# A change to a kernel

A Trainium2 kernel in Tile. Each change is traced through the code before it is run; then its result is given, and at the end why.

## The inputs

From the reference program:

~~~python
D_MODEL = 1024
BATCH = 1
SEQ = 1024
DEPTH = 1
DEC_BATCH = 8
DEC_SEQ = 4
PAST_LEN = 8192
PAGE_SIZE = 128
RET_HEADS = 4
RET_DK = D_MODEL // 8
RET_DV = 2 * RET_DK
RET_QK = RET_HEADS * RET_DK
RET_V = RET_HEADS * RET_DV
RET_CHUNK = 128
ROPE_BASE = 10000.0
SG_GROUPS = 4
SG_GW = D_MODEL // 8
SG_W = SG_GROUPS * SG_GW
SG_CHUNK = 128
X_HEADS = 4
X_DH = D_MODEL // 8
X_W = X_HEADS * X_DH
MEM_LEN = 256
N_BRANCH = 3
D_FF = 2816
CONV_W = 3
EPS = 1e-6
IN_WIDTHS = (RET_QK, RET_QK, RET_V, RET_V, SG_W, SG_W, X_W, N_BRANCH * D_MODEL)
IN_COLS = sum(IN_WIDTHS)
kernel_name = "retention_sgu_memxattn_convffn_step"
F32 = jnp.float32
_first_inputs = setup_inputs
_narrow_inputs = setup_inputs
~~~

The reference program's inputs, by name, type and shape:

~~~text
x_prompt: float32 [1, 1024, 1024]
x_sample: float32 [8, 4, 1024]
mem_prompt: float32 [1, 256, 1024]
state_ret: float32 [1, 8, 4, 128, 256]
state_conv: float32 [1, 8, 2, 5632]
cache_mem_k: float32 [1, 8, 256, 4, 128]
cache_mem_v: float32 [1, 8, 256, 4, 128]
norm_mix_g: float32 [1, 1024]
w_in: float32 [1, 1024, 7680]
b_gate: float32 [1, 3072]
ret_gn_g: float32 [1, 4, 256]
sg_ln_g: float32 [1, 512]
sg_ws: float32 [1, 4, 128, 128]
sg_bs: float32 [1, 4, 128]
mem_norm_g: float32 [1, 1024]
w_mem_kv: float32 [1, 1024, 1024]
w_br_ret: float32 [1, 1024, 1024]
w_br_sg: float32 [1, 512, 1024]
w_br_x: float32 [1, 512, 1024]
w_o: float32 [1, 1024, 1024]
norm_ffn_g: float32 [1, 1024]
w_up: float32 [1, 1024, 5632]
conv_w: float32 [1, 3, 5632]
conv_b: float32 [1, 5632]
w_down: float32 [1, 2816, 1024]
norm_final_g: float32 [1024]
~~~

## The kernel

This version passes the check below. Parts that the changes do not touch are left out, as marked.

~~~python
from collections import deque
from contextlib import ExitStack
import concourse.bass as bass
import concourse.tile as tile
from concourse import mybir
from concourse._compat import with_exitstack
F32 = mybir.dt.float32
F32R = mybir.dt.float32r
AF = mybir.ActivationFunctionType
ALU = mybir.AluOpType
AX = mybir.AxisListType
P = 128
D = 1024
TP = 1024
NSAMP = 32
T = TP + NSAMP
CH = ((0, 384), (384, 384), (768, 288))
H = 4
DK = 128
DV = 256
MEM = 256
NUP = 44
NFF = 22
EPS = 1e-6
NSLOT = 40
# ... lines 26 to 39 stand in the diff
    o += [("gc", 0), ("gc", 1)]
    o += [("bs", j) for j in range(4)]
    for m in range(8):
        if m < 6:
            o += [("gc", m + 2)]
        if m % 2 == 0:
            o += [("bx", m // 2)]
    o += [("ga", m) for m in range(8)]
    o += [("br", m) for m in range(8)]
    o += [("wo", m) for m in range(8)]
# ... lines 50 to 60 left out
SLABS = slab_order()
@with_exitstack
def step_kernel(ctx: ExitStack, tc: tile.TileContext, xT, memT, wslab, cst, ident_d, rope, vec, sgc, sgm, sgs,
                sret, kc, vc, hist, yT, sretp, cstate, ckT, cv, srets, sgv):
    nc = tc.nc
    cp = ctx.enter_context(tc.tile_pool(name="cp", bufs=1))
    wp = ctx.enter_context(tc.tile_pool(name="wp", bufs=1))
    sp = ctx.enter_context(tc.tile_pool(name="sp", bufs=1))
    app = ctx.enter_context(tc.tile_pool(name="app", bufs=2, space=bass.MemoryType.PSUM))
    pctx = ctx.enter_context(ExitStack())
    mpp = pctx.enter_context(tc.tile_pool(name="mpp", bufs=2, space=bass.MemoryType.PSUM))
    dp = ctx.enter_context(tc.tile_pool(name="dp", bufs=1, space=bass.MemoryType.DRAM))
    def slot(name, dt=F32, shape=None):
        return sp.tile(shape or [P, T], dt, tag="S", name=name, bufs=NSLOT)
    def small(name, shape, bufs=2):
        return cp.tile(shape, F32, tag=name, name=name, bufs=bufs)
    def mp():
        return mpp.tile([P, 3, 512], F32, tag="mp", name="mp")
    def ap():
        return app.tile([P, 512], F32, tag="ap", name="ap")
    def dma(out, in_):
        nc.sync.dma_start(out=out, in_=in_)
    def mm(out, l, r, start=True, stop=True):
        nc.tensor.matmul(out=out, lhsT=l, rhs=r, start=start, stop=stop)
    def act(out, in_, func=AF.Identity, scale=1.0, bias=0.0, **kw):
        nc.scalar.activation(out=out, in_=in_, func=func, scale=scale, bias=bias, **kw)
    def vtt(out, a, b, op):
        nc.vector.tensor_tensor(out=out, in0=a, in1=b, op=op)
    def ptt(out, a, b, op):
        nc.gpsimd.tensor_tensor(out=out, in0=a, in1=b, op=op)
    def stt(out, a, s, b, op0, op1):
        nc.vector.scalar_tensor_tensor(out=out, in0=a, scalar=s, in1=b, op0=op0, op1=op1)
    def f(t):
        return t.bitcast(F32)
# ... lines 95 to 98 left out
    raws, hil, wst = {}, {}, {"d": 0, "p": 0, "live": 0}
    def w_dma():
        i = wst["d"]
        if i < len(SLABS) and i - wst["p"] < 2:
            t = wp.tile([P, 1024], F32, tag="wr", name="wr", bufs=2)
            dma(t, wslab[i])
            raws[i] = t
            wst["d"] += 1
    def w_prep():
        i = wst["p"]
# ... lines 109 to 132 stand in the diff
    def step():
        while gens:
            try:
                next(gens[0])
                return True
            except StopIteration:
                gens.popleft()
        return False
    wait = []
    def later(n, fn):
        wait.append([n, fn])
    def hook(w=1.0):
        for e in wait:
            e[0] -= 1
        while wait and wait[0][0] <= 0:
            wait.pop(0)[1]()
        rate[1] += rate[0] * w
        while rate[1] >= 1.0:
            rate[1] -= 1.0
            step()
    def drain():
        while step():
            pass
    def fm(key, ops, kbase=0, free=True, corder=False):
        hi, lo = w_get(key)
        hv = hi.rearrange("p (k c) -> p k c", c=P)
        lv = lo.rearrange("p (k c) -> p k c", c=P)
        ps = mp()
        n = len(ops)
        if corder:
            w_ahead()
            for c, (c0, w) in enumerate(CH):
                for k in range(n):
                    rh, rl = ops[k]
                    for i, (a, r) in enumerate(((hv, rh), (hv, rl), (lv, rh))):
                        mm(ps[:, c, 0:w], a[:, kbase + k, :], r[:, c0:c0 + w],
                           start=(k == 0 and i == 0), stop=(k == n - 1 and i == 2))
                    hook(1.0 / 3)
        else:
            for k in range(n):
                rh, rl = ops[k]
                for i, (a, r) in enumerate(((hv, rh), (hv, rl), (lv, rh))):
                    for c, (c0, w) in enumerate(CH):
                        mm(ps[:, c, 0:w], a[:, kbase + k, :], r[:, c0:c0 + w],
                           start=(k == 0 and i == 0), stop=(k == n - 1 and i == 2))
                if k == 0 or k == 3:
                    w_ahead()
                hook()
        if free:
            w_free(key)
        return ps
    def tm(keys, ops, evac):
        ws = [w_get(k) for k in keys]
        wv = [(a.rearrange("p (k c) -> p k c", c=256), b.rearrange("p (k c) -> p k c", c=256)) for a, b in ws]
        for t in range(9):
            if t % 3 == 0:
                ps = mp()
            M = P if t < 8 else NSAMP
            o = ps[0:M, t % 3, 0:256]
            for k in range(8):
                wh, wl = wv[k // 4]
                ah, al = ops[k]
                sl = slice(t * P, t * P + M)
                mm(o, ah[:, sl], wh[:, k % 4, :], start=(k == 0), stop=False)
                mm(o, ah[:, sl], wl[:, k % 4, :], start=False, stop=False)
                mm(o, al[:, sl], wh[:, k % 4, :], start=False, stop=(k == 7))
                if k == 3 and t < 8:
                    hook()
            if t % 3 == 2:
                for j in range(3):
                    u = t - 2 + j
                    evac(u, ps[0:P if u < 8 else NSAMP, j, 0:256])
            if t == 1:
                w_ahead()
            if t < 8:
# ... lines 208 to 260 stand in the diff
            dma(xr[k], xT[k])
        cosT = slot("cosT")
        sinT = slot("sinT")
        cB = slot("cB")
        dma(ident, ident_d)
# ... lines 266 to 302 stand in the diff
            sw = slot("sw")
            out = slot(name)
            for (a, b) in ((0, 64), (64, 0)):
                for o, i in zip(seg(sw), psv(ps)):
                    nc.scalar.copy(out=o[a:a + 64], in_=i[b:b + 64])
            for o, i, c in zip(seg(out), psv(ps), seg(cosT)):
                vtt(o, i, c, ALU.mult)
            ptt(sw, sw, sinT, ALU.mult)
            vtt(out, out, sw, ALU.add)
            return out
        def silu_evac(ps):
            th = slot("th")
            out = slot("silu")
            scaled(out, ps)
            act(th, out, AF.Tanh, scale=0.5)
            stt(out, th, 1.0, out, ALU.add, ALU.mult)
# ... lines 319 to 327 stand in the diff
            s0 = [slot("s0", shape=[P, 4, DV]) for _ in range(2)]
            for i in range(2):
                dma(s0[i], sret[h, :, 4 * i:4 * i + 4, :])
            qs = qt[:, TP:T]
            ks = kt[:, TP:T]
# ... lines 333 to 338 stand in the diff
                nc.vector.bn_stats(out=bs[0:M], in_=src)
# ... lines 340 to 346 stand in the diff
                rt = slot("rt")
                rts[p] = rt
                for i in range(2):
                    sl = slice((2 * p + i) * P, (2 * p + i + 1) * P)
                    mm(a[:, i * P:(i + 1) * P], kt[:, sl], qt[:, sl])
                for i in range(2):
                    sl = slice((2 * p + i) * P, (2 * p + i + 1) * P)
                    nc.tensor.transpose(a[:, 256 + i * P:256 + (i + 1) * P], kt[:, sl], ident)
                vtt(rt[:, 0:256].rearrange("p (a b) -> p a b", a=2), a[:, 0:256].rearrange("p (a b) -> p a b", a=2),
                    cB[:, CDM + h * P:CDM + (h + 1) * P].unsqueeze(1).to_broadcast([P, 2, P]), ALU.mult)
                act(rt[:, 256:512], a[:, 256:512], scale=cB[:, CKD + h:CKD + h + 1])
            def B(n):
# ... lines 359 to 371 left out
                S[0] = new
                norm_rows(a[:, 256:512], rt[:, 512 + i * DV:512 + (i + 1) * DV], P, cB[:, CEQ + h:CEQ + h + 1])
            def C(p):
                rt = rts.pop(p)
                a = ap()
                for e in range(2):
                    for i in range(2):
                        nc.tensor.transpose(a[:, e * 256 + i * P:e * 256 + (i + 1) * P],
                                            rt[:, 512 + i * DV + e * P:512 + i * DV + (e + 1) * P], ident)
                for e in range(2):
                    stt(ot[e][:, p * 256:(p + 1) * 256], a[:, e * 256:(e + 1) * 256],
                        vecs[:, VGN + 2 * h + e:VGN + 2 * h + e + 1], silu[e][:, p * 256:(p + 1) * 256],
# ... lines 384 to 402 stand in the diff
                    norm_rows(sc[0][0:32, 0:256], st[0:32, 512:768], 32, cB[0:32, CES + h:CES + h + 1])
# ... lines 404 to 410 stand in the diff
                if i % 2:
                    later(2, lambda: dma(srets[h, :, 4 * (i // 2):4 * (i // 2) + 4, :], t))
            def SD():
                a = ap()
                for e in range(2):
                    nc.tensor.transpose(a[:, e * 32:e * 32 + 32], st[0:32, 512 + e * P:512 + (e + 1) * P],
                                        ident[0:32, 0:32])
                for e in range(2):
                    stt(ot[e][:, TP:T], a[:, e * 32:e * 32 + 32],
                        vecs[:, VGN + 2 * h + e:VGN + 2 * h + e + 1], silu[e][:, TP:T], ALU.mult, ALU.mult)
# ... lines 421 to 429 left out
        mops = []
        mss = []
        scr = [dp.tile([P, T], F32, name=f"scr{i}") for i in range(16)]
        scx = [dp.tile([P, T], F32, name=f"scx{i}") for i in range(8)]
        def memprep():
# ... lines 435 to 441 left out
            for i in range(2):
                hi = slot("mh", F32R, [P, 4, MEM])
                lo = slot("ml", F32R, [P, 4, MEM])
                for k in range(4):
                    g = vecs[:, VMN + 4 * i + k:VMN + 4 * i + k + 1]
                    act(hi[:, k, :], mraw[i][:, k, :], scale=g)
                    stt(lo[:, k, :], mraw[i][:, k, :], g, f(hi[:, k, :]), ALU.mult, ALU.subtract)
                    mops.append((hi[:, k, :], lo[:, k, :]))
                    yield
                sq = slot("msq", shape=[P, 4, MEM])
                ptt(sq, mraw[i], mraw[i], ALU.mult)
                yield
                vtt(sq[:, 0:2, :], sq[:, 0:2, :], sq[:, 2:4, :], ALU.add)
                o = s[:, i * MEM:(i + 1) * MEM]
                vtt(o, sq[:, 0, :], sq[:, 1, :], ALU.add)
                if i:
                    vtt(s[:, 0:MEM], s[:, 0:MEM], o, ALU.add)
# ... lines 459 to 543 stand in the diff
        sgS = slot("sgS")
        dma(sgC[:, 0:640], sgc[:, 0:640])
        dma(sgW[:, 0:1024], sgc[:, 640:1664])
        dma(sgS[:, 0:160], sgm)
        dma(sgS[0:32, 256:384], sgs)
        vt = lambda t: vg[t // 2][:, t % 2, :] if t < 8 else sgS[0:32, 512:1024]
        def sg_setup():
            vtt(sgW[:, 0:512].rearrange("p (a b) -> p a b", a=4), sgW[:, 0:512].rearrange("p (a b) -> p a b", a=4),
                sgS[:, 0:128].unsqueeze(1).to_broadcast([P, 4, P]), ALU.mult)
            vtt(sgS[0:32, 256:384].rearrange("p (a b) -> p a b", a=4),
                sgS[0:32, 256:384].rearrange("p (a b) -> p a b", a=4),
                sgS[0:32, 128:160].unsqueeze(1).to_broadcast([32, 4, 32]), ALU.mult)
# ... lines 556 to 558 left out
        def ln_row(t):
            M = P if t < 8 else 32
# ... lines 561 to 596 left out
        def kc_load(h):
            if h < H:
                kcl[h] = [slot("kc", shape=[P, 4, MEM]) for _ in range(2)]
                for i in range(2):
                    dma(kcl[h][i], kc[h, :, 4 * i:4 * i + 4, :])
        def vc_load(h):
            if h < H:
                vcl[h] = [slot("vc", shape=[P, 4, 2, P]) for _ in range(2)]
                for i in range(2):
                    dma(vcl[h][i], vc[h, :, 4 * i:4 * i + 4])
        def xattn(h):
            KT, VM = ktv
            q = xq[h]
            kcs = kcl.pop(h)
            vcs = vcl.pop(h)
            ox = slot("ox")
# ... lines 613 to 619 stand in the diff
                sm = small("xsm", [P, 2])
                rc = small("xrc", [P, 2])
                nc.vector.tensor_reduce(out=mx[0:M, 0:n], in_=src, axis=AX.X, op=ALU.max, negate=True)
                for i in range(n):
                    act(dst[:, i, :], src[:, i, :], AF.Exp, bias=mx[0:M, i:i + 1], accum_out=sm[0:M, i:i + 1])
                nc.vector.reciprocal(out=rc[0:M, 0:n], in_=sm[0:M, 0:n])
                for i in range(n):
                    nc.vector.tensor_scalar(out=dst[:, i, :], in0=dst[:, i, :], scalar1=rc[0:M, i:i + 1],
                                            scalar2=None, op0=ALU.mult)
# ... lines 629 to 686 left out
        def reload(idx, dst):
            raw = {}
# ... lines 689 to 697 left out
        scale = float(DK) ** -0.5
        def sv_unit(fh):
            def sv_evac(t, o):
                act(vt(t)[:, fh * 256:(fh + 1) * 256], o, AF.Gelu_apprx_tanh,
                    scale=rtok[0:P if t < 8 else NSAMP, t:t + 1])
# ... lines 703 to 711 left out
        rate[0] = 1.0
# ... lines 713 to 738 left out
        drain()
        rate[0] = 0.5
# ... lines 741 to 743 left out
        drain()
        rate[0] = 0.0
# ... lines 746 to 751 left out
        rate[0] = 1.0
        for m in range(8):
            if m < 6:
                thc.append(gate(("gc", m + 2), 2, m + 2))
            drain()
# ... lines 757 to 759 left out
        raw = {}
# ... lines 761 to 772 left out
        rate[0] = 1.0
# ... lines 774 to 787 left out
        drain()
        mops = []
# ... lines 790 to 802 left out
        ssq = slot("ssq")
        for m in range(8):
            ps = fm(("wo", m), mops)
            x2 = xres.pop(m)
            for o, i in zip(seg(x2), psv(ps)):
                stt(o, i, 0.5, o, ALU.mult, ALU.add)
            hh, hl = slot("hh", F32R), slot("hl", F32R)
            g = vecs[:, VNF + m:VNF + m + 1]
            act(hh, x2, scale=g)
            stt(hl, x2, g, f(hh), ALU.mult, ALU.subtract)
            h2.append((hh, hl))
            dma(scx[m], x2)
            if m == 0:
                ptt(ssq, x2, x2, ALU.mult)
            else:
                sq = slot("sq")
                ptt(sq, x2, x2, ALU.mult)
# ... lines 820 to 833 stand in the diff
        coll = slot("coll", shape=[P, NUP, 18])
        hsl = slot("hist")
        dma(hsl[:, 0:NUP * 16], hist)
        hv_ = hsl[:, 0:NUP * 16].rearrange("p (m b j) -> p m b j", b=8, j=2)
        x2t = []
        def conv(mt, ps):
            z = slot("z")
            zs = small("zs", [P, 8, 6], 2)
            nc.gpsimd.memset(z[:, 0:2], 0.0)
            nc.gpsimd.tensor_copy(zs[:, :, 0:2], hv_[:, mt])
            vtt(z[:, 2:770].rearrange("p (a b) -> p a b", a=2), ps[:, 0:2, 0:384],
                rst[:, 0:768].rearrange("p (a b) -> p a b", a=2), ALU.mult)
# ... lines 846 to 852 left out
            def steps():
                act(c[:, 0:TP], z[:, 2:1026], scale=w(2), bias=b)
                act(cs, zs[:, :, 2:6], scale=w(2), bias=b)
                nc.gpsimd.tensor_copy(coll[:, mt, 0:2], z[:, 1024:1026])
                nc.gpsimd.tensor_copy(coll[:, mt, 2:18].rearrange("p (b j) -> p b j", b=8), zs[:, :, 4:6])
                yield
                for j in (1, 0):
                    stt(c[:, 0:TP], z[:, j:j + TP], w(j), c[:, 0:TP], ALU.mult, ALU.add)
                    stt(cs, zs[:, :, j:j + 4], w(j), cs, ALU.mult, ALU.add)
                    yield
            return c, steps()
        acts = {}
        def gated_act(j, ca, ga, cb, gb):
# ... lines 866 to 872 stand in the diff
                ps = fm(("up", j), h2)
                if j == 0:
                    early["ps"] = ps
                    ps = fm(("up", NFF), h2)
                    drain()
                    ca, ga = early["a"]
                    cb, gb = conv(NFF, ps)
                    for _ in ga:
                        pass
                    act(ca, ca, AF.Gelu_apprx_tanh)
                    gens.append(gated_act(j, ca, ga, cb, gb))
                    continue
                ca, ga = conv(j, ps)
# ... lines 886 to 891 left out
                drain()
                gens.append(gated_act(j, ca, ga, cb, gb))
        def dn_get(g):
            ws = []
            for j in (2 * g, 2 * g + 1):
                hi, lo = w_get(("dn", j))
                ws.append((hi.rearrange("p (k c) -> p k c", c=P), lo.rearrange("p (k c) -> p k c", c=P)))
            return ws
        def terms(g, ws):
            r = []
            for x in range(2):
                ah, al = acts[2 * g + x]
                r += [(ws[x][0], ah), (ws[x][0], al), (ws[x][1], ah)]
            return r
        def dn_free(g):
            for j in (2 * g, 2 * g + 1):
                w_free(("dn", j))
                del acts[j]
        def down(g):
            ws = dn_get(g)
            tr = terms(g, ws)
            for m in range(8):
                ps = mp()
                for i, (a, r) in enumerate(tr):
                    for c, (c0, w) in enumerate(CH):
                        mm(ps[:, c, 0:w], a[:, m, :], r[:, c0:c0 + w], start=(i == 0), stop=(i == 5))
                for o, i in zip(seg(x2t[m]), psv(ps)):
                    vtt(o, o, i, ALU.add)
                if m == 1:
                    w_ahead()
# ... lines 922 to 973 stand in the diff
    c = np.zeros((P, NC_), np.float32)
    dk = float(DK) ** -0.5
    blk = (np.arange(32)[:, None] // 4 == np.arange(32)[None, :] // 4)
    ti = np.arange(32) % 4
    bm = (np.arange(32)[:, None] // 4 == np.arange(8)[None, :])
    for h in range(H):
        e = np.exp(-(n + 1.0) * lg[h])
        c[:, CDM + h * P:CDM + (h + 1) * P] = np.where(n[None, :] >= n[:, None], e[:, None] * dk, 0.0)
        c[:, CKD + h] = np.exp((127.0 - n) * lg[h]) * dk
# ... lines 983 to 990 stand in the diff
    ang = (pos[None, :] * inv[:, None]).astype(np.float32).astype(np.float64)
    co, si = np.cos(ang), np.sin(ang)
    rope = np.stack([np.concatenate([co, co]), np.concatenate([-si, si])]).astype(np.float32)
    sgm = np.zeros((P, 160), np.float32)
    sgm[:, 0:128] = n[None, :] >= n[:, None]
    sgm[0:32, 128:160] = blk & (ti[None, :] >= ti[:, None])
    return c, rope, sgm
def _layout(np, i):
    a = {k: np.asarray(v) for k, v in i.items()}
    g = lambda k: a[k][0]
    x = np.concatenate([a["x_prompt"][0], a["x_sample"].reshape(NSAMP, D)], 0)
# ... lines 1002 to 1004 left out
    w_in, mkv = g("w_in"), g("w_mem_kv")
    col = {"q": 0, "k": 512, "v": 1024, "g": 2048, "su": 3072, "sv": 3584, "xq": 4096,
           "ga": 4608, "gb": 5632, "gc": 6656}
    S = np.empty((len(SLABS), P, 1024), np.float32)
    def ktile(w, rows, cols):
        return w[rows[0]:rows[1], cols[0]:cols[1]].reshape(-1, P, cols[1] - cols[0]).transpose(1, 0, 2).reshape(P, -1)
    for n, key in enumerate(SLABS):
        t = key[0]
        m = key[1]
        full = (0, 1024)
        c128 = (m * P, m * P + P)
# ... lines 1016 to 1022 stand in the diff
            S[n] = ktile(w_in, full, (col[t] + m * P, col[t] + m * P + P))
        elif t in ("bs", "bx"):
            w = g("w_br_sg") if t == "bs" else g("w_br_x")
            S[n, :, 0:512] = ktile(w, (0, 512), (2 * m * P, 2 * m * P + P))
            S[n, :, 512:1024] = ktile(w, (0, 512), (2 * m * P + P, 2 * m * P + 2 * P))
        elif t == "br":
            S[n] = ktile(g("w_br_ret"), full, c128)
        elif t == "wo":
            S[n] = ktile(g("w_o"), full, c128)
        elif t == "up":
            S[n] = ktile(g("w_up"), full, c128)
# ... lines 1034 to 1042 left out
    ws, bs = g("sg_ws"), g("sg_bs")
# ... lines 1044 to 1082 left out
~~~

## The check

Each version is built for the chip and then run in the instruction-level simulator with its race detector on. The run must end, and the outputs must be finite and agree with the reference within bounds. A version can fail by a data race, a semaphore race, a deadlock, NaN or inf, wrong values, a read of memory that it has not written, or a refusal by the build. The simulator fills memory that was never written with NaN and refuses most reads of bytes that still belong to an earlier tile. Tile gives a tile its slot at its first write; tiles of one tag take their slots in the order in which the code first writes them, while other ready work may be reordered; a deadlock over slots is found when the kernel is built. The race detector takes semaphore waits and drains, with what follows from them, as order. Queue order serves between TensorE's matmuls and transposes, except in the row-tile case below; on another engine it does not order a compute instruction's write after an earlier compute instruction's read, whatever the distance. It also counts as data races, when nothing orders them, two engines on one PSUM bank and 32-partition quadrant, reads included; two matmuls from different row tiles of one tiling mode into one bank and quadrant; and two Pool instructions in which different Q7 cores both read or both write the same 16 partitions, the cores being counted from each operand's start partition. A wait on an engine's compute instruction covers its earlier compute instructions. Most reads of SBUF or PSUM bytes last written under another tensor's name are refused, padding included.

## Change 1, to the kernel above

~~~diff
--- before.py
+++ after.py
@@ -26,14 +26,14 @@
 VNM, VMN, VBG, VGN, VNF, VFN = 0, 8, 16, 40, 48, 56
 VCW, VCB = 64, 64 + 3 * NUP
 NV = VCB + NUP
-CDM, CQM, CDS, CKD, CEQ, CKS, CES = 0, 512, 768, 896, 900, 904, 936
-NC_ = 940
+CDM, CQM, CDS, CKD, CEQ, CKS, CES, CKM = 0, 512, 768, 896, 900, 904, 908, 912
+NC_ = 920
 def slab_order():
     o = []
     for h in range(H):
         o += [("q", h), ("k", h), ("g", 2 * h), ("g", 2 * h + 1), ("v", h, 0), ("v", h, 1)]
-    o += [("km", m) for m in range(4)] + [("vm", j) for j in range(4)]
-    o += [("su", m) for m in range(4)]
+    o += [("su", 0), ("km", 0), ("km", 1), ("su", 1), ("km", 2), ("km", 3)]
+    o += [("su", 2), ("vm", 0, 0), ("vm", 0, 1), ("su", 3), ("vm", 1, 0), ("vm", 1, 1)]
     o += [("sv", 0, 0), ("sv", 0, 1), ("xq", 0), ("sv", 1, 0), ("sv", 1, 1)]
     o += [("xq", m) for m in range(1, 4)]
     o += [("gb", m) for m in range(8)]
@@ -109,24 +109,28 @@
         while wst["d"] <= i:
             w_dma()
         raw = raws.pop(i)
-        hi = wp.tile([P, 1024], F32R, tag="wh", name="wh", bufs=3)
-        lo = wp.tile([P, 1024], F32R, tag="wl", name="wl", bufs=3)
+        if i < len(SLABS) - 1:
+            hi = wp.tile([P, 1024], F32R, tag="wh", name="wh", bufs=3)
+            lo = wp.tile([P, 1024], F32R, tag="wl", name="wl", bufs=3)
+        else:
+            hi, lo = slot("whs", F32R, [P, 1024]), slot("wls", F32R, [P, 1024])
+            wst["live"] -= 1
         nc.scalar.copy(out=hi, in_=raw)
-        (vtt if i % 2 and SLABS[i][0] in ("km", "vm") else ptt)(lo, raw, f(hi), ALU.subtract)
+        (vtt if i < 2 or SLABS[i][0] in ("km", "vm") and i % 2 else ptt)(lo, raw, f(hi), ALU.subtract)
         hil[SLABS[i]] = (hi, lo)
         wst["p"] += 1
         wst["live"] += 1
         w_dma()
     def w_get(key):
         while key not in hil:
-            assert wst["live"] < 3, key
+            assert wst["live"] < 3 or key in SLABS[-1:], key
             w_prep()
         return hil[key]
     def w_free(key):
         del hil[key]
         wst["live"] -= 1
     def w_ahead():
-        if wst["live"] < 3 and wst["p"] < len(SLABS):
+        if wst["live"] < 3 and wst["p"] < len(SLABS) - 1:
             w_prep()
     gens = deque()
     rate = [0.0, 0.0]
@@ -208,53 +212,70 @@
                 hook()
         for k in keys:
             w_free(k)
-    def split(src, name):
+    def split(src, name, sub=ptt):
         hi = slot(name + "h", F32R)
         lo = slot(name + "l", F32R)
         nc.scalar.copy(out=hi, in_=src)
-        ptt(lo, src, f(hi), ALU.subtract)
+        sub(lo, src, f(hi), ALU.subtract)
         return hi, lo
     def tcols(j):
         return (j * P, P) if j < 8 else (TP, NSAMP)
-    def rstd_tok(ssq, js, dst):
-        js = list(js)
+    def rstd_cols(src, w, dst, s3, fine=False):
+        hi, lo = s3[:, 0:w], s3[:, w:2 * w]
+        nc.scalar.copy(out=hi, in_=src)
+        vtt(lo, src, f(hi), ALU.subtract)
+        yield
         a = ap()
-        for j in js:
-            c0, w = tcols(j)
-            mm(a[0:w, j:j + 1], ssq[:, c0:c0 + w], ones)
-        grp = [(P, [j for j in js if j < 8]), (NSAMP, [j for j in js if j == 8])]
-        for w, g in grp:
-            if g:
-                s = slice(g[0], g[-1] + 1)
-                nc.vector.tensor_scalar(out=dst[0:w, s], in0=a[0:w, s], scalar1=1.0 / D, scalar2=EPS,
-                                        op0=ALU.mult, op1=ALU.add)
-                ptt(dst[0:w, s], dst[0:w, s], nhalf[0:w, s], ALU.pow)
-    def rstd_bc(src, js, out=None):
-        a = ap()
-        js = list(js)
-        base = tcols(js[0])[0]
-        end = base
-        for j in js:
-            c0, w = tcols(j)
-            mm(a[:, c0 - base:c0 - base + w], src[0:w, j:j + 1].to_broadcast([w, P]), ident[0:w, 0:w])
-            end = c0 + w
-        if out is None:
-            nc.scalar.copy(out=rst[:, base:end], in_=a[:, 0:end - base])
-        return a
+        mm(a[:, 0:w], ones, hi, stop=False)
+        mm(a[:, 0:w], ones, lo, start=False)
+        t = slot("rn")
+        ms, y2 = t[:, 0:w], t[:, w:2 * w]
+        act(dst, a[:, 0:w], AF.Abs_reciprocal_sqrt, scale=1.0 / D, bias=epst)
+        nc.vector.tensor_scalar(out=ms, in0=a[:, 0:w], scalar1=1.0 / D, scalar2=EPS, op0=ALU.mult, op1=ALU.add)
+        if fine:
+            yield
+        vtt(y2, dst, dst, ALU.mult)
+        vtt(y2, y2, ms, ALU.mult)
+        if fine:
+            yield
+        nc.vector.tensor_scalar(out=y2, in0=y2, scalar1=-0.5, scalar2=1.5, op0=ALU.mult, op1=ALU.add)
+        vtt(dst, dst, y2, ALU.mult)
+        yield
+    def rstd_all(src):
+        hi, lo = slot("rsh", F32R), slot("rsl", F32R)
+        nc.scalar.copy(out=hi, in_=src)
+        vtt(lo, src, f(hi), ALU.subtract)
+        yield
+        yield
+        ms, y2 = slot("rms"), slot("ry2")
+        for c0, w in CH:
+            a = ap()
+            mm(a[:, 0:w], ones, hi[:, c0:c0 + w], stop=False)
+            mm(a[:, 0:w], ones, lo[:, c0:c0 + w], start=False)
+            act(rst[:, c0:c0 + w], a[:, 0:w], AF.Abs_reciprocal_sqrt, scale=1.0 / D, bias=epst)
+            nc.vector.tensor_scalar(out=ms[:, c0:c0 + w], in0=a[:, 0:w], scalar1=1.0 / D, scalar2=EPS,
+                                    op0=ALU.mult, op1=ALU.add)
+            yield
+        vtt(y2, rst, rst, ALU.mult)
+        vtt(y2, y2, ms, ALU.mult)
+        nc.vector.tensor_scalar(out=y2, in0=y2, scalar1=-0.5, scalar2=1.5, op0=ALU.mult, op1=ALU.add)
+        vtt(rst, rst, y2, ALU.mult)
+        yield
     def scaled(t, ps):
         for o, i, r in zip(seg(t), psv(ps), seg(rst)):
             vtt(o, i, r, ALU.mult)
     with tc.manual_schedule():
         vecs = cp.tile([P, NV], F32, name="vecs")
         ident = cp.tile([P, P], F32, name="ident")
-        ones = cp.tile([P, 1], F32, name="ones")
+        ones = cp.tile([P, P], F32R, name="ones")
+        epst = cp.tile([P, 1], F32, name="epst")
         nhalf = cp.tile([P, 9], F32, name="nhalf")
         rst = cp.tile([P, T], F32, name="rst")
         rtok = cp.tile([P, 9], F32, name="rtok")
         xr = [slot("xr") for _ in range(8)]
         dma(vecs, vec)
+        dma(xr[0], xT[0])
         w_dma()
-        dma(xr[0], xT[0])
         dma(xr[1], xT[1])
         w_dma()
         for k in range(2, 8):
@@ -266,37 +287,55 @@
         dma(cosT, rope[0])
         dma(sinT, rope[1])
         dma(cB[:, 0:NC_], cst)
-        nc.vector.memset(ones, 1.0)
         nc.vector.memset(nhalf, -0.5)
+        warm = cp.tile([P, 9], F32, name="warm")
+        act(warm, nhalf)
+        nc.vector.memset(f(ones), 1.0)
+        nc.vector.memset(epst, EPS)
         hops = [(slot("hh", F32R), slot("hl", F32R)) for _ in range(8)]
-        sst = slot("sst")
-        w_prep()
         for k in range(8):
             hh, hl = hops[k]
             g = vecs[:, VNM + k:VNM + k + 1]
             act(hh, xr[k], scale=g)
             stt(hl, xr[k], g, f(hh), ALU.mult, ALU.subtract)
-            sq = slot("sq") if k else sst
-            if k % 2:
-                ptt(sq, xr[k], xr[k], ALU.mult)
-            else:
-                act(sq, xr[k], AF.Square)
-            if k:
-                vtt(sst, sst, sq, ALU.add)
+            if k == 0:
+                w_prep()
+        sst = xr[7]
         nc.vector.tensor_scalar(out=vecs[:, VBG:VBG + 32], in0=vecs[:, VBG:VBG + 32], scalar1=0.5, scalar2=None,
                                 op0=ALU.mult)
         def xnorm():
-            for _ in range(9):
-                yield
-            rstd_tok(sst, range(9), rtok)
-            yield
+            for _ in range(5):
+                yield
+            for k in range(8):
+                act(xr[k], xr[k], AF.Square)
+                for a, b in {2: ((1, 0),), 4: ((3, 2), (3, 1)), 6: ((5, 4), (5, 3)), 7: ((7, 6), (7, 5))}.get(k, ()):
+                    vtt(xr[a], xr[a], xr[b], ALU.add)
+                yield
+            for _ in range(8):
+                yield
+            yield from rstd_all(sst)
             for j in range(3):
-                rstd_bc(rtok, range(3 * j, 3 * j + 3))
-                yield
+                a = ap()
+                for i in range(3):
+                    t = 3 * j + i
+                    c0 = t * P
+                    w = min(P, T - c0)
+                    nc.tensor.transpose(a[0:w, i * P:(i + 1) * P], rst[:, c0:c0 + w], ident)
+                n = 3 if j < 2 else 2
+                nc.vector.tensor_copy(rtok[:, 3 * j:3 * j + n], a[:, 0:384].rearrange("p (a b) -> p a b", b=P)[:, 0:n, 0])
+                if j == 2:
+                    nc.vector.tensor_copy(rtok[0:NSAMP, 8:9], a[0:NSAMP, 256:257])
+                yield
+            early["g"] = silu_evac(early["ps"])
+            yield
+            vtt(early["q"], early["q"], rst, ALU.mult)
+            yield
+            vtt(early["k"], early["k"], rst, ALU.mult)
+            yield
             vtt(cosT, cosT, rst, ALU.mult)
+            yield
             vtt(sinT, sinT, rst, ALU.mult)
             yield
-            early["q"] = rope_evac(early["ps"], "q")
         early = {}
         gens.append(xnorm())
         def rope_evac(ps, name):
@@ -319,9 +358,8 @@
             return out
         gam = [1.0 - 2.0 ** (-5 - h) for h in range(H)]
         outq = []
-        def retention(h, qt, kt, silu, V, st):
+        def retention(h, qt, kt, silu, V, st, s3):
             V8 = lambda n: V[n // 4][:, (n % 4) * 256:(n % 4) * 256 + 256]
-            vs = st[0:NSAMP, 256:512]
             ot = [slot("ort"), slot("ort")]
             rts = {}
             S = [None]
@@ -333,6 +371,7 @@
             qm = st[:, 0:256].rearrange("p (b t) -> p b t", b=8)
             kdm = [None]
             def norm_rows(src, dst, M, eps):
+                nc.scalar.copy(out=dst, in_=src)
                 bs = small("bst", [P, 6])
                 mv = small("mv", [P, 2])
                 rs = small("grs", [P, 1])
@@ -340,7 +379,7 @@
                 nc.vector.bn_aggr(out=mv[0:M], in_=bs[0:M])
                 ptt(rs[0:M], mv[0:M, 1:2], eps, ALU.add)
                 ptt(rs[0:M], rs[0:M], nhalf[0:M, 0:1], ALU.pow)
-                nc.vector.tensor_scalar(out=dst, in0=src, scalar1=mv[0:M, 0:1], scalar2=rs[0:M],
+                nc.vector.tensor_scalar(out=dst, in0=dst, scalar1=mv[0:M, 0:1], scalar2=rs[0:M],
                                         op0=ALU.subtract, op1=ALU.mult)
             def A(p):
                 a = ap()
@@ -384,19 +423,24 @@
                         ALU.mult, ALU.mult)
             def SA():
                 a = ap()
-                mm(a[0:32, 0:32], ks, qs)
-                nc.tensor.transpose(a[0:32, 128:256], ks, ident)
-                kdm[0] = slot("kdm", shape=[P, 8, P])
-                vtt(st[0:32, 768:800], a[0:32, 0:32], cB[0:32, CDS + 32 * h:CDS + 32 * h + 32], ALU.mult)
-                vtt(kdm[0][0:32], a[0:32, 128:256].unsqueeze(1).to_broadcast([32, 8, P]),
-                    cB[0:32, CKS + 8 * h:CKS + 8 * h + 8].unsqueeze(2).to_broadcast([32, 8, P]), ALU.mult)
-                ptt(qm, qs.unsqueeze(1).to_broadcast([P, 8, 32]),
+                ks3 = st[:, 928:1024]
+                nc.vector.tensor_copy(ks3.rearrange("p (a b) -> p a b", a=3), ks.unsqueeze(1).to_broadcast([P, 3, NSAMP]))
+                mm(a[0:96, 0:32], ks3, qs)
+                nc.tensor.transpose(a[0:96, 128:256], ks3, ident)
+                kdm[0] = slot("kdm", F32R, [P, 8, P])
+                vtt(st[0:96, 768:800], a[0:96, 0:32], cB[0:96, CDS + 32 * h:CDS + 32 * h + 32], ALU.mult)
+                act(st[0:96, 800:928], a[0:96, 128:256], scale=cB[0:96, CKS + h:CKS + h + 1])
+                nc.scalar.copy(out=s3[0:96, 256:416], in_=st[0:96, 768:928])
+                vtt(s3[64:96, 256:416], st[64:96, 768:928], f(s3[64:96, 256:416]), ALU.subtract)
+                vtt(kdm[0][0:96], f(s3[0:96, 288:416]).unsqueeze(1).to_broadcast([96, 8, P]),
+                    cB[0:96, CKM:CKM + 8].unsqueeze(2).to_broadcast([96, 8, P]), ALU.mult)
+                vtt(qm, qs.unsqueeze(1).to_broadcast([P, 8, 32]),
                     cB[:, CQM:CQM + 256].rearrange("p (b t) -> p b t", b=8), ALU.mult)
             sc = [None]
             def SC(i):
                 if i == 0:
                     sc[0] = ap()
-                    mm(sc[0][0:32, 0:256], st[0:32, 768:800], vs, stop=False)
+                    mm(sc[0][0:32, 0:256], s3[0:96, 256:288], s3[0:96, 0:256], stop=False)
                 for b in range(4 * i, 4 * i + 4):
                     mm(sc[0][0:32, 0:256], qm[:, b, :], s0[i][:, b % 4, :], start=False, stop=(b == 7))
                 if i == 1:
@@ -404,7 +448,7 @@
             def SB(i):
                 a = ap()
                 for j in range(2):
-                    mm(a[:, j * DV:(j + 1) * DV], kdm[0][0:32, 2 * i + j, :], vs)
+                    mm(a[:, j * DV:(j + 1) * DV], kdm[0][0:96, 2 * i + j, :], s3[0:96, 0:256])
                 t = s0[i // 2]
                 o = t[:, (2 * i) % 4:(2 * i) % 4 + 2, :].rearrange("p a b -> p (a b)")
                 stt(o, o, gam[h] ** 4, a, ALU.mult, ALU.add)
@@ -459,85 +503,105 @@
                 yield
         for h in range(H):
             rate[0] = 25.5 / 32 if h else 1.0
-            ps = fm(("q", h), hops)
+            qt = rope_evac(fm(("q", h), hops), "q")
+            if h == 0:
+                early["q"] = qt
+            kt = rope_evac(fm(("k", h), hops), "k")
+            if h == 0:
+                early["k"] = kt
+            ps = fm(("g", 2 * h), hops)
             if h:
-                qt = rope_evac(ps, "q")
-                kt = rope_evac(fm(("k", h), hops), "k")
+                s0 = silu_evac(ps)
             else:
                 early["ps"] = ps
-                ps = fm(("k", h), hops)
-                drain()
-                qt = early["q"]
-                kt = rope_evac(ps, "k")
-            silu = [silu_evac(fm(("g", 2 * h + e), hops)) for e in range(2)]
+            ps = fm(("g", 2 * h + 1), hops)
+            while h == 0 and "g" not in early:
+                step()
+            silu = [s0 if h else early["g"], silu_evac(ps)]
             drain()
             V = [slot("V") for _ in range(2)]
             st = slot("st")
-            def v_evac(t, o, V=V, st=st):
+            s3 = slot("s3", F32R)
+            def v_evac(t, o, V=V, st=st, s3=s3):
                 if t < 8:
                     act(V[t // 4][:, (t % 4) * 256:(t % 4) * 256 + 256], o, scale=rtok[:, t:t + 1])
                 else:
-                    act(st[0:NSAMP, 256:512], o, scale=rtok[0:NSAMP, 8:9])
+                    r = rtok[0:NSAMP, 8:9]
+                    for b in (0, 32, 64):
+                        act(s3[b:b + 32, 0:256], o, scale=r)
+                    act(st[32:64, 256:512], o, scale=r)
+                    vtt(s3[32:64, 0:256], st[32:64, 256:512], f(s3[32:64, 0:256]), ALU.subtract)
             if h == H - 1:
                 gens.append(memprep())
                 rate[0] = 1.0
             tm((("v", h, 0), ("v", h, 1)), hops, v_evac)
             drain()
-            gens.append(retention(h, qt, kt, silu, V, st))
-        rate[0] = 0.8
+            gens.append(retention(h, qt, kt, silu, V, st, s3))
         kt_m = slot("ktm", shape=[P, 4, MEM])
         v_m = slot("vm", shape=[P, 2, 512])
         mrs = cp.tile([P, 2], F32, name="mrs")
-        rstd_tok(mss[0], range(2), mrs)
         mbc = slot("mbc")
-        ps1 = mp()
-        ps = mp()
-        for m in range(4):
+        def mem_norm():
+            mr3 = slot("mr3", F32R)
+            yield from rstd_cols(mss[0][:, 0:MEM], MEM, mbc[:, 0:MEM], mr3)
+            a = ap()
+            for i in range(2):
+                nc.tensor.transpose(a[:, i * P:(i + 1) * P], mbc[:, i * P:(i + 1) * P], ident)
+            nc.vector.tensor_copy(mrs, a[:, 0:256].rearrange("p (a b) -> p a b", b=P)[:, :, 0])
+            yield
+        def k_unit(m):
             hi, lo = w_get(("km", m))
             hv = hi.rearrange("p (k c) -> p k c", c=P)
             lv = lo.rearrange("p (k c) -> p k c", c=P)
-            o = ps1[:, m, 0:MEM] if m < 3 else ps[:, 2, 0:MEM]
+            ps = mp()
+            o = ps[:, 0, 0:MEM]
             for k in range(8):
                 rh, rl = mops[k]
                 for i, (a, r) in enumerate(((hv, rh), (hv, rl), (lv, rh))):
                     mm(o, a[:, k, :], r, start=(k == 0 and i == 0), stop=(k == 7 and i == 2))
-                if k == 1 or k == 5:
+                if k == 1:
                     w_ahead()
                 if k % 4 == 3:
                     hook()
             w_free(("km", m))
-            if m == 2:
-                nc.scalar.copy(out=mbc[:, 0:MEM], in_=rstd_bc(mrs, range(2), out=mbc)[:, 0:MEM])
-                vtt(kt_m[:, 0:3, :], ps1[:, 0:3, 0:MEM], mbc[:, 0:MEM].unsqueeze(1).to_broadcast([P, 3, MEM]), ALU.mult)
-        for j in range(4):
-            hi, lo = w_get(("vm", j))
-            hv = hi.rearrange("p (k c) -> p k c", c=512)
-            lv = lo.rearrange("p (k c) -> p k c", c=512)
-            for k in range(2):
-                kk = 2 * j + k
-                ah, al = mops[kk]
-                for t in range(2):
-                    ts_ = slice(t * P, (t + 1) * P)
-                    mm(ps[:, t, :], ah[:, ts_], hv[:, k, :], start=(kk == 0), stop=False)
-                    mm(ps[:, t, :], ah[:, ts_], lv[:, k, :], start=False, stop=False)
-                    mm(ps[:, t, :], al[:, ts_], hv[:, k, :], start=False, stop=(kk == 7))
-                w_ahead()
-                hook()
-            w_free(("vm", j))
-        vtt(kt_m[:, 3, :], ps[:, 2, 0:MEM], mbc[:, 0:MEM], ALU.mult)
-        for t in range(2):
-            act(v_m[:, t, :], ps[:, t, :], scale=mrs[:, t:t + 1])
-        dma(ckT, kt_m)
-        dma(cv, v_m)
-        ktv = [kt_m.rearrange("p a b -> p (a b)"), v_m.rearrange("p a b -> p (a b)")]
+            vtt(kt_m[:, m, :], o, mbc[:, 0:MEM], ALU.mult)
+        def v_unit(m):
+            keys = (("vm", m, 0), ("vm", m, 1))
+            wv = [[x.rearrange("p (k c) -> p k c", c=256) for x in w_get(k)] for k in keys]
+            ps = mp()
+            for t in range(2):
+                o = ps[:, t, 0:256]
+                for k in range(8):
+                    wh, wl = wv[k // 4]
+                    ah, al = [x[:, t * P:(t + 1) * P] for x in mops[k]]
+                    mm(o, ah, wh[:, k % 4, :], start=(k == 0), stop=False)
+                    mm(o, ah, wl[:, k % 4, :], start=False, stop=False)
+                    mm(o, al, wh[:, k % 4, :], start=False, stop=(k == 7))
+                    if k % 4 == 3:
+                        hook()
+                if t == 0:
+                    w_ahead()
+            for k in keys:
+                w_free(k)
+            vtt(v_m[:, :, m * 256:(m + 1) * 256], ps[:, 0:2, 0:256], mrs.unsqueeze(2).to_broadcast([P, 2, 256]), ALU.mult)
         su = []
+        rate[0] = 27 / 40
+        gens.appendleft(mem_norm())
         for m in range(4):
             ps = fm(("su", m), hops)
             t = slot("su")
             scaled(t, ps)
             act(t, t, AF.Gelu_apprx_tanh)
             su.append(t)
+            if m < 2:
+                k_unit(2 * m)
+                k_unit(2 * m + 1)
+            else:
+                v_unit(m - 2)
         drain()
+        later(2, lambda: dma(ckT, kt_m))
+        later(2, lambda: dma(cv, v_m))
+        ktv = [kt_m.rearrange("p a b -> p (a b)"), v_m.rearrange("p a b -> p (a b)")]
         vg = [slot("vg", shape=[P, 2, 512]) for _ in range(4)]
         sgC = slot("sgC")
         sgW = slot("sgW")
@@ -613,7 +677,7 @@
             ys = slot("ys")
             qm = ys[:, 0:256].rearrange("p (b t) -> p b t", b=8)
             qmask = cB[:, CQM:CQM + 256].rearrange("p (b t) -> p b t", b=8)
-            ptt(qm, q[:, TP:T].unsqueeze(1).to_broadcast([P, 8, 32]), qmask, ALU.mult)
+            vtt(qm, q[:, TP:T].unsqueeze(1).to_broadcast([P, 8, 32]), qmask, ALU.mult)
             xt = {}
             def soft(src, dst, M, n):
                 mx = small("xmx", [P, 2])
@@ -820,14 +884,9 @@
                 vtt(ssq, ssq, sq, ALU.add)
             xload(m + 2)
         def fnorm():
-            for _ in range(8):
-                yield
-            rstd_tok(ssq, range(9), rtok)
-            yield
-            yield
-            for j in range(3):
-                rstd_bc(rtok, range(3 * j, 3 * j + 3))
-                yield
+            for _ in range(3):
+                yield
+            yield from rstd_all(ssq)
             early["a"] = conv(0, early["ps"])
         gens.append(fnorm())
         rate[0] = 1.0
@@ -866,7 +925,7 @@
             yield from gb
             vtt(ca, ca, cb, ALU.mult)
             yield
-            acts[j] = split(ca, "ac")
+            acts[j] = split(ca, "ac", vtt if j == NFF - 1 else ptt)
             yield
         def up(g):
             for j in (2 * g, 2 * g + 1):
@@ -922,52 +981,86 @@
                 step()
             dn_free(g)
         G = NFF // 2
+        FG = 2
         up(0)
         for m in range(8):
             x2t.append(slot("x2"))
             dma(x2t[m], scx[m])
         for g in range(1, G):
             up(g)
-            down(g - 1)
-        drain()
-        dma(cstate, coll)
-        pctx.close()
-        tp_ = ctx.enter_context(tc.tile_pool(name="tpp", bufs=6, space=bass.MemoryType.PSUM))
+            if g <= G - FG:
+                down(g - 1)
         ssf = slot("ssf")
-        rsy = cp.tile([P, 9], F32, name="rsy")
-        ws = dn_get(G - 1)
-        tr = terms(G - 1, ws)
-        FCH = ((0, 512, range(0, 4)), (512, 256, range(4, 6)), (768, 288, range(6, 9)))
+        rsy = slot("rsy")
+        sy3 = slot("sy3", F32R)
+        FCH = ((0, 512), (512, 288), (800, 256))
         def fin(c):
-            c0, w, js = FCH[c]
-            rstd_tok(ssf, js, rsy)
-            yield
-            a = rstd_bc(rsy, js, out=rsy)
-            for m in range(8):
-                y = slot("y")
-                stt(y[:, 0:w], x2t[m][:, c0:c0 + w], vecs[:, VFN + m:VFN + m + 1], a[:, 0:w], ALU.mult, ALU.mult)
-                dma(yT[m, :, c0:c0 + w], y[:, 0:w])
-                if m % 4 == 3:
-                    yield
-        for c, (c0, w, js) in enumerate(FCH):
-            for m in range(8):
-                ps = tp_.tile([P, 512], F32, tag="tp", name="tp")
-                for i, (a, r) in enumerate(tr):
-                    mm(ps[:, 0:w], a[:, m, :], r[:, c0:c0 + w], start=(i == 0), stop=(i == 5))
-                o = x2t[m][:, c0:c0 + w]
-                vtt(o, o, ps[:, 0:w], ALU.add)
-                if m == 0:
-                    act(ssf[:, c0:c0 + w], o, AF.Square)
+            c0, w = FCH[c]
+            r = rsy[:, c0:c0 + w]
+            if c < 2:
+                yield
+            yield from rstd_cols(ssf[:, c0:c0 + w], w, r, sy3, fine=True)
+            for m in range(0, 8, 2):
+                y = slot("y", shape=[P, 2, 512])
+                for i in range(2):
+                    if i or c < 2:
+                        ptt(y[:, i, 0:w], x2t[m + i][:, c0:c0 + w], r, ALU.mult)
+                    else:
+                        stt(y[:, i, 0:w], x2t[m + i][:, c0:c0 + w], vecs[:, VFN + m + i:VFN + m + i + 1], r,
+                            ALU.mult, ALU.mult)
+                if c == 2:
+                    dma(yT[m:m + 2, :, c0:c0 + w].rearrange("m p t -> p m t"), y[:, :, 0:w])
                 else:
-                    sq = slot("sq")
-                    act(sq[:, 0:w], o, AF.Square)
-                    ptt(ssf[:, c0:c0 + w], ssf[:, c0:c0 + w], sq[:, 0:w], ALU.add)
-                if m >= 2:
-                    step()
+                    later(2, lambda m=m, y=y: dma(yT[m:m + 2, :, c0:c0 + w].rearrange("m p t -> p m t"),
+                                                  y[:, :, 0:w]))
+                yield
+        trs = []
+        def fin_evac(c, us, pss):
+            c0, w = FCH[c]
+            sl = slice(c0, c0 + w)
+            sqs = {}
+            for m in us:
+                vtt(x2t[m][:, sl], x2t[m][:, sl], pss[m], ALU.add)
+            for m in us:
+                sqs[m] = ssf[:, sl] if m == 0 else slot("sq")[:, 0:w]
+                act(sqs[m], x2t[m][:, sl], AF.Square)
+            for m in us:
+                if m:
+                    vtt(ssf[:, sl], ssf[:, sl], sqs[m], ALU.add)
+            for m in us:
+                if c < 2 or m % 2:
+                    act(x2t[m][:, sl], x2t[m][:, sl], scale=vecs[:, VFN + m:VFN + m + 1])
+        rate[0] = 1.0
+        for c, (c0, w) in enumerate(FCH):
+            for ms in ((range(0, 6), (6, 7)) if c == 0 else (range(0, 3), range(3, 6), (6, 7))):
+                pss = {}
+                for m in ms:
+                    if m % 3 == 0:
+                        ps = mp()
+                    pss[m] = ps[:, m % 3, 0:w]
+                if c == 2 and 7 in pss:
+                    pss[7] = ap()[:, 0:w]
+                for x in range(FG):
+                    if c == 0 and m == 5:
+                        while wst["p"] < len(SLABS):
+                            w_prep()
+                        if x == FG - 1:
+                            drain()
+                            act(warm, vecs[:, 0:9], AF.Abs_reciprocal_sqrt)
+                            dma(cstate, coll)
+                        trs.append(terms(G - FG + x, dn_get(G - FG + x)))
+                    for m in ms:
+                        for i, (a, r) in enumerate(trs[x]):
+                            mm(pss[m], a[:, m, :], r[:, c0:c0 + w], start=(x == 0 and i == 0),
+                               stop=(x == FG - 1 and i == 5))
+                        if x == FG - 1:
+                            if m % 3 == 2 or m == 7 or (m == 6 and c == 2):
+                                fin_evac(c, [u for u in ms if m - m % 3 <= u <= m and (c < 2 or m < 7 or u == 7)], pss)
+                            if c:
+                                hook()
             drain()
             gens.append(fin(c))
         drain()
-        dn_free(G - 1)
 def _consts(np):
     lg = np.log1p(-2.0 ** (-5.0 - np.arange(4))).astype(np.float32).astype(np.float64)
     n = np.arange(P)
@@ -983,8 +1076,11 @@
         c[:, CEQ + h] = EPS * np.exp(-2.0 * (n + 1.0) * lg[h])
         es = np.exp(-(ti + 1.0) * lg[h])
         c[0:32, CDS + 32 * h:CDS + 32 * h + 32] = np.where(blk & (ti[None, :] >= ti[:, None]), es[:, None] * dk, 0.0)
-        c[0:32, CKS + 8 * h:CKS + 8 * h + 8] = bm * (np.exp((3.0 - ti) * lg[h]) * dk)[:, None]
+        c[0:32, CKS + h] = np.exp((3.0 - ti) * lg[h]) * dk
         c[0:32, CES + h] = EPS * np.exp(-2.0 * (ti + 1.0) * lg[h])
+    c[0:32, CKM:CKM + 8] = bm
+    for a, b in ((CDS, CDS + 128), (CKS, NC_)):
+        c[32:64, a:b] = c[64:96, a:b] = c[0:32, a:b]
     c[:, CQM:CQM + 256] = bm.T.reshape(1, 256)
     inv = np.power(np.float32(10000.0), -np.arange(0, DK, 2, dtype=np.float32) / np.float32(DK))
     pos = np.concatenate([np.arange(TP), 8192 + ti]).astype(np.float32)
@@ -1016,7 +1112,7 @@
         if t == "km":
             S[n] = ktile(mkv, full, c128)
         elif t == "vm":
-            S[n] = ktile(mkv, (m * 256, m * 256 + 256), (512, 1024))
+            S[n] = ktile(mkv, (key[2] * 512, key[2] * 512 + 512), (512 + m * 256, 768 + m * 256))
         elif t in ("v", "sv"):
             S[n] = ktile(w_in, (key[2] * 512, key[2] * 512 + 512), (col[t] + m * 256, col[t] + m * 256 + 256))
         elif t in col:
~~~

### Trace

1. Hunks in order.
- Constants: `CES` 908, `CKM` 912, `NC_` 920.
- Slab order: su/km/vm interleaved; vm keys get three parts.
- `w_prep`: the last slab goes to "S" slots `whs`/`wls`; `w_get`/`w_ahead` limits change.
- `rstd_tok`/`rstd_bc` replaced by `rstd_cols`/`rstd_all` (ones matmul, `Abs_reciprocal_sqrt`, one Newton step).
- `ones` becomes F32R [P,P]; new `epst`, `warm`; `nc.vector.memset(f(ones), 1.0)`.
- `xnorm`: in-place squares of `xr`, `rtok` by transposes, early q/k scaled afterwards.
- `retention`: new F32R slot `s3`, three-block sample operands, `norm_rows` copies first.
- Head loop, `v_evac`, `mem_norm`, `k_unit`, `v_unit`.
- `xattn` qm on VectorE; `fnorm` uses `rstd_all`; last split on VectorE.
- Final down stage: `mp` tiles replace `tpp`, FG=2, paired `y` stores.
- `_consts`, `_layout` follow.

2. Constants. CDS 768..896, CKD 896..900, CEQ 900..904, CKS+h 904..908, CES+h 908..912, CKM 912..920 = `NC_`. Rows 32:96 are copied for 768..896 and 904..920. `SA` reads `cB[0:96]` only in those ranges, so every read is covered.

3. `ones`. It is declared `cp.tile([P, P], F32R, name="ones")`. Its only writer is `nc.vector.memset(f(ones), 1.0)`, and `f` is `t.bitcast(F32)`, so the write has output dtype float32. It is read as the stationary float32r operand in `mm(a[:, 0:w], ones, hi[:, c0:c0 + w], stop=False)` and in `rstd_cols`. The other float32r matmul operands are written through their F32R view: `hi` by `nc.scalar.copy(out=hi, ...)` or `act`, `lo` by `ptt`/`vtt`/`stt`, `hh` by `act`, `hl` by `stt`, `s3` by `act`/`nc.scalar.copy`/`vtt` and `kdm[0]` by `vtt`. `f()` appears on reads only. `ones` is therefore the single matmul operand whose producer writes plain float32 into a float32r tensor. The old `ones` was F32 and was multiplied with the F32 `ssq`. The Trainium skill, "DMA: Bandwidth & Descriptors", states that a float32r destination always counts as a cast from float32, so the two types are not interchangeable on the write side. It does not say whether the build checks the producer of a float32r matmul operand. The suspicion stays open, and it would show at build time.

4. `xnorm` sum. k=2: x1+=x0. k=4: x3+=x2, x3+=x1. k=6: x5+=x4, x5+=x3. k=7: x7+=x6, x7+=x5. Each add follows the squares of both operands, so `sst = xr[7]` holds all eight. The squares follow the `hh`/`hl` reads in program order, and Tile tracks that dependency.

5. `xnorm` timing at rate 1.0, 8 hooks per `fm`. Yields: 5+8+8 = 21; `rstd_all` gives 2+3+1, steps 22..27; transposes take 28..30; step 31 runs `silu_evac(early["ps"])`.
- q covers hooks 1..8, k 9..16, g0 17..24, g1 25..32.
- `early["ps"]` is set after hook 24, before step 31.
- `mp` has 2 buffers: g0 is held while g1 fills the other, and g0 is released at step 31.
- Step 32 scales q, and `drain()` scales k, then cos and sin.
- Head 0's rope used the unscaled tables. `rst` is per column and the rope is linear, so scaling afterwards gives the same value.
- `silu_evac(ps)` for g1 comes after `rst` is final at step 27.

6. `rtok`. For j=2, t=8: c0=1024, w=32, so the transpose writes `a[0:32, 256:384]`. The copies read columns 0 and 128 on all rows and `a[0:32, 256:257]`, all written. `rst` is identical on every partition, so column 0 of a transpose is the token's value. The Newton step y(1.5−0.5·y²·ms) has the right form. `act` and `tensor_scalar` read one PSUM tile from two engines; Tile serializes that same-bank pair.

7. `s3`. `v_evac` writes v_hi to rows 0:32, 32:64 and 64:96, then replaces rows 32:64 with v−v_hi. Both SBUF inputs start at partition 32. In `SA`, `ks3` = `st[:, 928:1024]` is written on all rows. `st[0:96, 768:928]` holds scores and scaled keys. The copy puts hi into `s3[0:96, 256:416]`, and rows 64:96 become lo, with both inputs at partition 64.
- The K=96 product is hi·vhi + hi·vlo + lo·vhi, which is right for `SC` and for `SB` through `kdm` from columns 288:416.
- The matmul and the transpose in `a` use disjoint columns, each with its own start, and nothing accumulates.
- The `SC` group mixes K=96 float32r with K=128 float32, and all operands start at partition 0, the same row tile.

8. `norm_rows`. The copy writes `dst`, `bn_stats` still reads `src`, and the final op works in place on `dst`. The values are unchanged.

9. Memory K/V. `memprep` is drained after head 3's `tm`. `mem_norm` is placed first and needs 4 steps; at 27/40 the 8 hooks of `fm(("su",0))` give 5, so `mbc` and `mrs` exist before `k_unit(0)`, which reads `mbc`.
- The key order su0, km0, km1, su1, km2, km3, su2, vm00, vm01, su3, vm10, vm11 matches the order of use.
- `v_unit` needs two live slabs plus at most one ahead, which is 3.
- The layout rows `key[2]*512` and columns `512+m*256` match `wv[k // 4]` and `v_m[:, :, m*256:]`.
- The deferred `ckT`/`cv` stores fire on later hooks; the `wait` list is first-in first-out.

10. `fnorm`. 3+6 yields end at step 9, and step 10 runs `conv(0, early["ps"])`. `early["ps"]` is set after hook 8, so the order holds. Both `mp` buffers are held as before.

11. Final stage, G=11. `down(0..8)` runs, leaving groups 9 and 10 with dn 18..21. Three slabs go in `wh`/`wl` and the last in slots, provided those four close `SLABS`; those lines are left out.
- `m == 5` holds for both x: after allocation m=5, and after the x=0 loop m=5 again. For `(6, 7)`, m=7, so `trs` has two entries.
- x=0 uses `acts[18]` and `acts[19]`, finished by the `drain()` inside `up(10)`; x=1 drains first.
- Evacuations for c<2: m=2 → 0..2, m=5 → 3..5, m=7 → 6,7. For c=2: m=6 → 6, m=7 → 7.
- The norm weight is applied in `fin_evac` when `c < 2 or m % 2`, otherwise in the `stt`, so exactly once each.
- `sy3` needs 2w ≤ 1024 of 1056 columns, which fits.

12. Deferred `y` stores. `fin(0)` takes 9 steps over the 8 hooks of c=1, and `drain()` finishes it; its last stores fire in c=2. `fin(1)` is similar, but its last `later(2)` entries need two further hooks.
- In c=2, hooks 1..8 give: yield, four `rstd_cols` yields (hooks 2..5), then y0 at hook 6, y2 at hook 7, y4 at hook 8, and y6 in `drain()`.
- y0 fires at hook 8. y2 has count 1, y4 and y6 have count 2, and no hook follows, because `drain()` calls only `step()`.
- The `for ms` loop holds all the hooks: 3+3+2 = 8. On the printed lines, `yT[2:8, :, 512:800]` is never stored.
- This rests on `rate[1]` being below 1 on entry, which `hook` guarantees, and no flush of `wait` is printed before `_consts`.

13. Correction check of step 12. `rstd_cols` with `fine=True` yields after the split, after `ms`, after `y2`, and at the end, which is 4. The count stands, so three stores of chunk 1 are dropped. The simulator fills unwritten memory with NaN, so `yT` would carry NaN in those columns.

14. Ranking. The float32 write of `ones` would be met first, at build, but no stated rule makes that refusal certain. The missing stores follow from counting the printed lines and hold on every schedule. The forecast is NaN in the output `yT`, with a build refusal over `ones` as the second candidate.

Verdict before the run: it produces NaN or inf (chance of passing: 6 in 100).

### Result

The version produced NaN or inf.

~~~text
output 0 (1, 1024, 1024): relative error nan (under 2e-2 is asked for); farthest at (0, 512, 256): nan for 0.6660199761390686; 221184 of 1048576 elements are not finite
output 1 (8, 4, 1024): relative error 3.802e-05 (under 2e-2 is asked for); farthest at (5, 0, 445): -1.2150392532348633 for -1.2155715227127075
output 2 (1, 1, 4, 128, 256): relative error 7.193e-06 (under 2e-2 is asked for); farthest at (0, 0, 3, 2, 52): -1.1666820049285889 for -1.1668727397918701
output 3 (1, 1, 2, 5632): relative error 1.344e-06 (under 2e-2 is asked for); farthest at (0, 0, 1, 5522): -3.345856189727783 for -3.345871925354004
output 4 (1, 1, 256, 4, 128): relative error 4.381e-07 (under 2e-2 is asked for); farthest at (0, 0, 86, 0, 108): 2.3977391719818115 for 2.3977296352386475
output 5 (1, 1, 256, 4, 128): relative error 4.384e-07 (under 2e-2 is asked for); farthest at (0, 0, 49, 2, 86): -6.293654441833496 for -6.293644905090332
output 6 (1, 8, 4, 128, 256): relative error 5.505e-05 (under 2e-2 is asked for); farthest at (0, 3, 1, 2, 235): -0.4239376485347748 for -0.4235025942325592
output 7 (1, 8, 2, 5632): relative error 2.430e-05 (under 2e-2 is asked for); farthest at (0, 5, 1, 3272): 7.449278354644775 for 7.448858261108398
output 8 (1, 8, 4, 512): relative error 6.101e-07 (under 2e-2 is asked for); farthest at (0, 4, 0, 372): 7.819701671600342 for 7.819718837738037
~~~

## Trying a fix

Step 12 found this: output 0's 221184 non-finite elements are 6 × 128 × 288, the three `later` stores of `fin(1)` for `yT[2:8, :, 512:800]`, and (0, 512, 256) is their first element. A repair must empty `wait` once `drain()` has ended each `fin`.

~~~diff
--- before.py
+++ after.py
@@ -1060,4 +1060,6 @@
                                 hook()
             drain()
+            while wait:
+                wait.pop(0)[1]()
             gens.append(fin(c))
         drain()
~~~

When c is 2, `drain()` ends `fin(1)` and the loop then issues its three remaining stores before `fin(2)` takes a slot; `fin(2)` itself defers none. Each lambda holds its own `m`, `y`, `c0` and `w`. The other eight outputs already agree, and the build passed with `ones` as written. The small risk lies in wrong values that the NaN masked in output 0; the stores come earlier than further slot use, so a new deadlock is unlikely. Chance of passing: 94 in 100.

The patched version passed the check.

The run confirms the cause and the cure: output 0 is now finite and within bounds, though the patched version was not run on a chip. The patch writes no wait of its own; Tile gives the three stores the waits that they need. The try says that a repair must empty `wait` after each `fin`, which is stricter than the fault asks: only the entries of `fin(1)` have too few hooks left. The last three of `fin(0)` fire in c=2 without a flush, and `fin(2)` defers none. The flush also runs when `c` is 1, so the last three stores of `fin(0)` give up their countdown and are issued before the matmuls of c=2; no run tested that part alone.

## Why change 1 failed

The deciding rule comes from the code: a deferred call runs only when something pops `wait`, and in the failing version only `hook()` does; `step()` and `drain()` never touch it. Before the change `fin` called `dma` directly, so none of its stores could be left queued. A chip would be harmed too: the program holds no DMA for those bytes, so they keep their earlier contents (not run).

The trace in hindsight. Step 12 decided it, and step 13's recount of four yields holds. Step 9 miscounts: `mem_norm` needs 3 steps, not 4, because `rstd_cols` without `fine` yields twice and one `yield` follows the `mrs` copy. Its conclusion, that `mbc` and `mrs` exist in time, stands.

The doubt of step 3, a build refusal over `nc.vector.memset(f(ones), 1.0)`, is settled: the build accepted it, and the patched version keeps that line. This settles nothing about the chip.

Step 11 rested on the left-out tail of `slab_order`, step 9 on left-out lines of `memprep` that fill `mss`, and step 12 on no flush standing in unprinted lines. The agreement of outputs 1 to 8 and the pass of the patched version support the first two; the message of the failing run confirms the third.

To carry over. When a change moves work into a countdown queue such as `later`, count the ticks that remain after each entry is queued, up to the end of the kernel. Every entry needs either enough ticks or a flush that comes after it is queued.
